# A change to a kernel

A Trainium2 kernel in Tile. Each change is traced through the code before it is run; then its result is given, and at the end why.

## The inputs

From the reference program:

~~~python
D_MODEL = 2048
BATCH = 1
SEQ = 256
DEPTH = 2
CHUNK = 64
Q_BLOCK = 128
HEAD_DIM = 128
N_HEADS = D_MODEL // HEAD_DIM
SB_HEADS = N_HEADS // 2
DIFF_HEADS = N_HEADS - SB_HEADS
SB_DIM = HEAD_DIM
DIFF_QK_DIM = HEAD_DIM // 2
DIFF_V_DIM = HEAD_DIM
ROT_DIM = DIFF_QK_DIM // 4
ROPE_THETA = 500000.0
SB_WIDTH = SB_HEADS * SB_DIM
DIFF_QK_WIDTH = DIFF_HEADS * 2 * DIFF_QK_DIM
DIFF_V_WIDTH = DIFF_HEADS * DIFF_V_DIM
MIX_WIDTH = SB_WIDTH + DIFF_V_WIDTH
IN_WIDTH = 3 * SB_WIDTH + 2 * DIFF_QK_WIDTH + DIFF_V_WIDTH
D_FF = (-(-8 * D_MODEL // 3) + 255) // 256 * 256
EPS = 1e-6
kernel_name = "stickbreak_diffattn_hybrid_encoder"
_drawn_inputs = setup_inputs
def setup_inputs(seed: int = 0) -> dict:
    key = jax.random.key(seed)
    ks = jax.random.split(key, 16)
    f32 = jnp.float32
    def nrm(k, shape, fan_in):
        return jax.random.normal(k, shape, f32) * (fan_in ** -0.5)
    def gain(k, shape):
        return 1.0 + 0.02 * jax.random.normal(k, shape, f32)
    return {
        "x": jax.random.normal(ks[0], (BATCH, SEQ, D_MODEL), f32),
        "w_in": nrm(ks[1], (DEPTH, D_MODEL, IN_WIDTH), D_MODEL),
        "w_o": nrm(ks[2], (DEPTH, MIX_WIDTH, D_MODEL), MIX_WIDTH),
        "sb_out_norm": gain(ks[3], (DEPTH, SB_HEADS, SB_DIM)),
        "diff_subln": gain(ks[4], (DEPTH, DIFF_HEADS, DIFF_V_DIM)),
        "lambda_q1": 0.1 * jax.random.normal(ks[5], (DEPTH, DIFF_QK_DIM), f32),
        "lambda_k1": 0.1 * jax.random.normal(ks[6], (DEPTH, DIFF_QK_DIM), f32),
        "lambda_q2": 0.1 * jax.random.normal(ks[7], (DEPTH, DIFF_QK_DIM), f32),
        "lambda_k2": 0.1 * jax.random.normal(ks[8], (DEPTH, DIFF_QK_DIM), f32),
        "pre_mix_norm": gain(ks[9], (DEPTH, D_MODEL)),
        "post_mix_norm": gain(ks[10], (DEPTH, D_MODEL)),
        "pre_ffn_norm": gain(ks[11], (DEPTH, D_MODEL)),
        "post_ffn_norm": gain(ks[12], (DEPTH, D_MODEL)),
        "w_gate": nrm(ks[13], (DEPTH, D_MODEL, D_FF), D_MODEL),
        "w_up": nrm(ks[14], (DEPTH, D_MODEL, D_FF), D_MODEL),
        "w_down": nrm(ks[15], (DEPTH, D_FF, D_MODEL), D_FF),
    }
def setup_inputs(seed=0):
    import zlib
    import numpy as np
    out = dict(_drawn_inputs(seed))
    spreads = {}
    factors = {'sb_out_norm': 3.381, 'diff_subln': 4.005, 'post_ffn_norm': 3.664}
    for name, (base, spread) in spreads.items():
        noise = np.random.default_rng([zlib.crc32(name.encode()), seed]).standard_normal(out[name].shape)
        drawn = base * np.exp(spread * noise) if base else spread * noise
        out[name] = __import__('jax').numpy.asarray(drawn.astype(out[name].dtype))
    for name, factor in factors.items():
        out[name] = (out[name] * factor).astype(out[name].dtype)
    return out
~~~

## The kernel

This version passes the check below. Parts that the changes do not touch are left out, as marked.

~~~python
import math
from contextlib import ExitStack
import concourse.bass as bass
import concourse.tile as tile
from concourse import mybir
from concourse._compat import with_exitstack
from concourse.masks import make_identity
F32 = mybir.dt.float32
F32R = mybir.dt.float32r
BF16 = mybir.dt.bfloat16
AF = mybir.ActivationFunctionType
ALU = mybir.AluOpType
AX = mybir.AxisListType
PSUM = bass.MemoryType.PSUM
P = 128
D = 2048
S = 256
L = 2
NT = S // P
KT = D // P
NH = 8
FF = 5632
CW = 512
EPS = 1e-6
NEG = -1e30
LOOKAHEAD = 4
PACE = 2
DEFER_ACT = 7
# ... lines 29 to 35 stand in the diff
SEVEN = (2, 4, 5, 6)
FIRST_SEVEN = (4, 6)
FIRST_ORDER = (0, 1, 3, 2, 7, 4, 6, 5)
FORM_AT = {1: 4, 2: 6, 4: 5, 5: 2}
DOWN_SEVEN = (3, 6, 9, 12, 15, 18)
WARM = 13
LEVEL = 232
EARLY = 4
X_BACK = 12
def lambda_init(layer):
    return 0.8 - 0.6 * math.exp(-0.3 * layer)
def weight_order():
    order = []
    def queue_pair(name, l, kp, c):
        order.append((name, l, kp, c))
        return len(order) - 1
    plan = []
    sevens, plain = set(), set()
    for l in range(L):
        lay = {"in": {}, "o": {}, "gate": {}, "up": {}, "down": {}}
        for n, (ca, cb) in enumerate(PAIRS):
            for kp in IN_ORDER if n else range(KT // 2):
                lay["in"][ca, kp] = queue_pair("w_in", l, kp, ca)
                lay["in"][cb, kp] = queue_pair("w_in", l, kp, cb)
                if kp in IN_NOW[l][n]:
                    plain.add(lay["in"][cb, kp])
        order_o = [(c, kp) for kp in KP_O for c in (0, 1)]
        order_o += [(c, kp) for c in (2, 3) for kp in range(KT // 2)]
        lay["order_o"] = order_o
        for c, kp in order_o:
            lay["o"][c, kp] = queue_pair("w_o", l, kp, c)
        for c in range(FF // CW):
            for kp in FIRST_ORDER if c == 0 else range(KT // 2):
                lay["gate"][c, kp] = queue_pair("w_gate", l, kp, c)
                lay["up"][c, kp] = queue_pair("w_up", l, kp, c)
                if kp in (FIRST_SEVEN if c == 0 else SEVEN):
                    sevens.add(lay["up"][c, kp])
        for half in range(2):
            for kp in range(FF // P // 2):
                for c in (2 * half, 2 * half + 1):
                    lay["down"][c, kp] = queue_pair("w_down", l, kp, c)
                if kp in DOWN_SEVEN:
                    sevens.add(lay["down"][2 * half + 1, kp])
        plan.append(lay)
    return order, plan, sevens, plain
def weights_laid_out(inputs):
    import numpy as np
    order = weight_order()[0]
    out = np.empty((len(order), P, 2 * CW), np.float32)
    for o, (name, l, kp, c) in zip(out, order):
        w = inputs[name][l, kp * 2 * P : (kp + 1) * 2 * P, c * CW : (c + 1) * CW]
        o[...] = w.reshape(2, P, CW).transpose(1, 0, 2).reshape(P, 2 * CW)
    return out
# ... lines 89 to 95 stand in the diff
        self.passing = self.more("passing")
        self.sums = self.more("sums")
        self.late = None
    def more(self, what):
        return self.tc.alloc_tile_pool(name=f"{self.name}_{what}", bufs=4, reuse_waits="tile")
    def end_of_sums(self):
        self.sums.release()
        self.sums = None
        self.late = self.more("late")
    def tile(self, *args, **kw):
        for tags, pool in ((self.PASSING, self.passing), (self.SUMS, self.sums), (self.LATE, self.late)):
            if kw["tag"] in tags:
                return pool.tile(*args, **kw)
        return self.lasting.tile(*args, **kw)
    def release(self):
        for pool in (self.late, self.passing, self.lasting):
            pool.release()
@with_exitstack
def kernel_body(
    ctx: ExitStack,
    tc: tile.TileContext,
    x: bass.AP,
    lambda_q1: bass.AP,
    lambda_k1: bass.AP,
    lambda_q2: bass.AP,
    lambda_k2: bass.AP,
    post_mix_norm: bass.AP,
    post_ffn_norm: bass.AP,
    rope: bass.AP,
    x_columns: bass.AP,
    gain_columns: bass.AP,
    weights_in_turn: bass.AP,
    out: bass.AP,
):
    nc = tc.nc
    const = ctx.enter_context(tc.tile_pool(name="const", bufs=1))
    small = ctx.enter_context(tc.tile_pool(name="small", bufs=4))
    wpool = ctx.enter_context(tc.tile_pool(name="wpool", bufs=1))
    ps = ctx.enter_context(tc.tile_pool(name="ps", bufs=1, space=PSUM))
    def acc_bank(name):
        return ps.tile([P, CW], F32, tag="acc", bufs=4, name=name)
    def bank(name):
        return ps.tile([P, CW], F32, tag="b", bufs=3, name=name)
    def last_bank(name):
        return ps.tile([P, CW], F32, tag="o", bufs=1, name=name)
    def four_banks(odd, names):
        makers = (bank, bank, bank, last_bank) if odd else (acc_bank,) * 4
        return [make(n) for make, n in zip(makers, names)]
# ... lines 144 to 148 left out
    def fetch(upto):
        while len(raws) < min(upto, len(stream)):
# ... lines 151 to 162 left out
            raw = wpool.tile([P, 2, CW], F32, tag="raw", bufs=4, name=f"raw{i}")
# ... lines 164 to 166 left out
    def summed(i):
        sums[i] = mix_raw[0].tile([P, 2, CW], F32, tag="T", bufs=mix_raw[2], name=f"T{i}")
        loads.append(nc.sync.dma_start(sums[i], stream[i]))
        nc.gpsimd.dma_start(sums[i][:, 0, :], stream[i - 1][:, 0, :], accum_op=ALU.add)
    mix_pool = [None]
    mix_raw = [None, 0, 0, 0]
    def mixed_weights(i):
        g, u = raws[i - 1], raws[i]
        hi = wpool.tile([P, 2, CW], F32R, tag="hi", bufs=6, name=f"hi{i}")
# ... lines 176 to 181 left out
        if i in plain:
            nc.vector.tensor_tensor(out=u[:, 0, :], in0=g[:, 0, :], in1=u[:, 0, :], op=ALU.add)
        split(hi, lo, u)
        t2 = u[:, 1, :]
        nc.vector.tensor_tensor(out=t2, in0=u[:, 0, :], in1=t2, op=ALU.add)
        nc.vector.tensor_tensor(out=g[:, 0, :], in0=t2, in1=g[:, 0, :], op=ALU.subtract)
        nc.vector.tensor_tensor(out=g[:, 1, :], in0=t2, in1=g[:, 1, :], op=ALU.add)
# ... lines 189 to 193 left out
    def feed(upto):
        fetch(upto)
        while fed[0] < min(upto, len(stream)):
# ... lines 197 to 202 left out
            hi = wpool.tile([P, 2, CW], F32R, tag="hi", bufs=6, name=f"hi{i}")
# ... lines 204 to 224 left out
    def load_x(t, h, src=None):
        cols = slice(h * D // 2, (h + 1) * D // 2)
# ... lines 227 to 241 left out
    spare = bank("spare")
# ... lines 243 to 246 left out
    ident = const.tile([P, P], F32, name="ident")
    make_identity(nc, ident)
# ... lines 249 to 253 left out
    lamsign = const.tile([P, L, 4], F32, name="lamsign")
    def late_constants(pool):
# ... lines 256 to 267 left out
        nc.vector.tensor_copy(ident16, ident)
        nc.gpsimd.memset(hidden, NEG)
# ... lines 270 to 272 left out
        nc.gpsimd.memset(lamsign, 1.0)
        lprod = pool.tile([P, 2, L * 64], F32, tag="t2", name="lprod")
        lsum = pool.tile([P, 2, L], F32, tag="t2", name="lsum")
        for i in range(2):
            nc.vector.tensor_tensor(out=lprod[:, i, :], in0=lams[:, 2 * i, :], in1=lams[:, 2 * i + 1, :], op=ALU.mult)
            nc.vector.tensor_reduce(
                out=lsum[:, i, :], in_=lprod[:, i, :].rearrange("p (l d) -> p l d", l=L), axis=AX.X, op=ALU.add
            )
        nc.scalar.activation(lsum, lsum, AF.Exp)
        for l in range(L):
            c0 = 80 + l * NH
            nc.vector.tensor_scalar_mul(gains[:, c0 : c0 + NH], gains[:, c0 : c0 + NH], 1.0 - lambda_init(l))
            for q in range(2):
                col = lamsign[:, l, 2 * q + 1 : 2 * q + 2]
# ... lines 287 to 290 left out
    nc.gpsimd.memset(eps, EPS)
    def rsqrt(dst, src, inv, nm):
        n = dst.shape[-1]
        m = small.tile([P, 2, 4], F32, tag="rsq", bufs=4, name=f"rsq_{nm}")
        u, ms = m[:, 0, 0:n], m[:, 1, 0:n]
        nc.scalar.activation(u, src, AF.Ln, scale=inv, bias=eps)
        nc.scalar.activation(dst, u, AF.Exp, scale=-0.5)
        nc.vector.tensor_scalar(out=ms, in0=src, scalar1=inv, scalar2=EPS, op0=ALU.mult, op1=ALU.add)
        nc.vector.tensor_tensor(out=u, in0=dst, in1=dst, op=ALU.mult)
        nc.vector.tensor_tensor(out=u, in0=u, in1=ms, op=ALU.mult)
        nc.vector.tensor_scalar(out=u, in0=u, scalar1=-0.5, scalar2=1.5, op0=ALU.mult, op1=ALU.add)
        nc.vector.tensor_tensor(out=dst, in0=dst, in1=u, op=ALU.mult)
    def transposed(t, g0, tiles, cols=range(4)):
        for cg in cols:
            pb = bank(f"xT_ps{t}_{cg}")
            for j in range(4):
                k = cg * 4 + j
                nc.tensor.transpose(pb[:, j * P : (j + 1) * P], x_part(t, k * P, P), ident)
            for j in range(4):
                k = cg * 4 + j
                rounded = nc.scalar.activation(
                    tiles[k][:, 0, t * P : (t + 1) * P], pb[:, j * P : (j + 1) * P], AF.Copy, scale=gains[:, g0 + k : g0 + k + 1]
                )
            for j in range(4):
                k = cg * 4 + j
                rest = nc.vector.scalar_tensor_tensor(
                    out=tiles[k][:, 1, t * P : (t + 1) * P],
                    in0=pb[:, j * P : (j + 1) * P],
                    scalar=gains[:, g0 + k : g0 + k + 1],
                    in1=tiles[k][:, 0, t * P : (t + 1) * P].bitcast(F32),
                    op0=ALU.mult,
                    op1=ALU.subtract,
                )
        return rounded, rest
    def x_tiles(nm):
        return [x_pool[0].tile([P, 2, S], F32R, tag="xT", bufs=KT, name=f"{nm}_{k}") for k in range(KT)]
    def inv_rms(t, pool, nm, parts=None):
        ss = small.tile([P, 1], F32, tag="ssx", name=f"ssx_{nm}_{t}")
        part = small.tile([P, 4], F32, tag="ssp", name=f"ssp_{nm}_{t}")
        for h in range(4):
            if parts is None:
                junk = pool.tile([P, CW], F32, tag="t2", name=f"junk_{nm}_{t}_{h}")
                nc.scalar.activation(junk, x_part(t, h * CW, CW), AF.Square, accum_out=part[:, h : h + 1])
            else:
                nc.scalar.activation(parts[h], parts[h], AF.Square, accum_out=part[:, h : h + 1])
        nc.vector.tensor_reduce(out=ss, in_=part, axis=AX.X, op=ALU.add)
        rs = small.tile([P, 3], F32, tag="rs", bufs=4, name=f"rs_{nm}_{t}")
        rsqrt(rs[:, 0:1], ss, 1.0 / D, f"{nm}_{t}")
# ... lines 339 to 346 stand in the diff
        running.append([clock[0] + n, gen])
# ... lines 348 to 356 stand in the diff
                except StopIteration:
                    running.remove(e)
    def run_until(done):
        while not done():
            tick()
    def unit(accs, stat, i, kp, toks, first, last, ahead=LOOKAHEAD):
        hi, lo = weights(i, ahead)
        for kk in range(2):
            tick()
            k = 2 * kp + kk
            for t in toks:
                st = stat[k]
                sh, sl = st[:, 0, t * P : (t + 1) * P], st[:, 1, t * P : (t + 1) * P]
                a = accs[t]
                nc.tensor.matmul(a, sh, hi[:, kk, :], start=first and kk == 0, stop=False)
                nc.tensor.matmul(a, sh, lo[:, kk, :], start=False, stop=False)
                nc.tensor.matmul(a, sl, hi[:, kk, :], start=False, stop=last and kk == 1)
    def evac_chunk(pool, acc, mg, ssm, gpost, c, t, nm):
        junk = pool.tile([P, CW], F32, tag="t2", name=f"jm_{nm}_{t}_{c}")
        nc.scalar.activation(junk, acc, AF.Square, accum_out=ssm[t][:, c : c + 1])
        if c % 2 == 0:
            mg[t, c // 2] = pool.tile([P, 2, CW], F32, tag="qk", bufs=4, name=f"mg_{nm}_{t}_{c}")
        m = mg[t, c // 2][:, c % 2, :]
        nc.vector.tensor_tensor(out=m, in0=acc, in1=gpost[:, c * CW : (c + 1) * CW], op=ALU.mult)
    def evac_sum(pool, acc, mg, ssm, gpost, c, t, nm):
        m = mg[t, c // 2][:, c % 2, :]
        nc.vector.tensor_tensor(out=m, in0=acc, in1=m, op=ALU.add)
        junk = pool.tile([P, CW], F32, tag="t2", name=f"jm_{nm}_{t}_{c}")
        nc.scalar.activation(junk, m, AF.Square, accum_out=ssm[t][:, c : c + 1])
        nc.vector.tensor_tensor(out=m, in0=m, in1=gpost[:, c * CW : (c + 1) * CW], op=ALU.mult)
    def rescale(mg, ssm, t, nm, then=None):
        tot = small.tile([P, 2], F32, tag="tot", name=f"tot_{nm}_{t}")
        nc.vector.tensor_reduce(out=tot[:, 0:1], in_=ssm[t], axis=AX.X, op=ALU.add)
        rsqrt(tot[:, 1:2], tot[:, 0:1], 1.0 / D, f"{nm}_{t}_p")
        for c in range(4):
            sl = x_part(t, c * CW, CW)
            nc.vector.scalar_tensor_tensor(
                out=sl, in0=mg[t, c // 2][:, c % 2, :], scalar=tot[:, 1:2], in1=sl, op0=ALU.mult, op1=ALU.add
            )
            if then is not None:
                then(t, c)
    def store(t, c):
        cols = slice(c * CW, (c + 1) * CW)
        nc.sync.dma_start(ov[t][:, cols], x_part(t, c * CW, CW))
    def norm_pair(pool, ob, mix, mixed, h0, gcol, nm):
        ss = small.tile([P, 4], F32, tag="oss", name=f"oss_{nm}")
        for i in range(4):
            junk = pool.tile([P, CW], F32, tag="t2", name=f"jo_{nm}_{i}")
            nc.scalar.activation(junk[:, 0:P], ob[:, i * P : (i + 1) * P], AF.Square, accum_out=ss[:, i : i + 1])
        yield
        rs = small.tile([P, 4], F32, tag="ors", name=f"ors_{nm}")
        rsqrt(rs, ss, 1.0 / P, nm)
        on = pool.tile([P, 4, P], F32, tag="t2", name=f"on_{nm}")
# ... lines 410 to 415 stand in the diff
            yield 1
        for j in range(2):
            mix[h0 + j] = pool.tile([P, 2, S], F32R, tag="mix" + nm[0], bufs=NH, name=f"mix_{nm}_{j}")
        pb = bank(f"oT_ps_{nm}")
        for i in range(4):
            nc.tensor.transpose(pb[:, i * P : (i + 1) * P], on[:, i, :], ident)
        for j in range(2):
            nc.scalar.activation(
                mix[h0 + j][:, 0, :], pb[:, j * S : (j + 1) * S], AF.Copy, scale=gains[:, gcol + j : gcol + j + 1]
            )
            nc.vector.scalar_tensor_tensor(
                out=mix[h0 + j][:, 1, :],
                in0=pb[:, j * S : (j + 1) * S],
                scalar=gains[:, gcol + j : gcol + j + 1],
                in1=mix[h0 + j][:, 0, :].bitcast(F32),
                op0=ALU.mult,
                op1=ALU.subtract,
            )
# ... lines 434 to 441 stand in the diff
            for j in range(2):
                cols = slice((2 * hp + j) * P, (2 * hp + j + 1) * P)
                w = st["w"][hp, j]
                o0 = ob[:, j * S : j * S + P]
                o1 = ob[:, j * S + P : (j + 1) * S]
                nc.tensor.matmul(o0, w[0], v[:, 0, cols], start=True, stop=True)
                nc.tensor.matmul(o1, w[1], v[:, 0, cols], start=True, stop=False)
                nc.tensor.matmul(o1, w[2], v[:, 1, cols], start=False, stop=True)
            yield
            h0 = g * 4 + 2 * hp
            g0 = (64 if kind == "sb" else 80) + l * NH + h0
            yield from norm_pair(pool, ob, mix, mixed, h0 + (0 if kind == "sb" else NH), g0, nm)
    def stick_weights(pool, l, g, st):
        q, k = st["q"], st["k"]
        for hp in range(2):
            nm = f"sb{l}_{g}_{hp}"
            while claims[0] or not clear(10):
                yield 1
            claims[0] += 1
            za, zb = bank(f"za_{nm}"), bank(f"zb_{nm}")
            za3 = za.rearrange("p (h q) -> p h q", h=2)
            zb3 = zb[:, 0:S].rearrange("p (h q) -> p h q", h=2)
            for j in range(2):
                h = 2 * hp + j
                nc.tensor.matmul(
                    za3[:, j, :], k[:, h, 0:P], q[:, h, :], start=j == 0, stop=False, skip_group_check=True
                )
                nc.tensor.matmul(
                    zb3[:, j, :], k[:, h, P:S], q[:, h, P:S], start=j == 0, stop=False, skip_group_check=True
                )
            mask = hidden.unsqueeze(1).to_broadcast([P, 2, P])
            nc.tensor.matmul(za3[:, :, 0:P], ident16, mask, start=False, stop=False, skip_group_check=True)
            nc.tensor.matmul(zb3, ident16, mask, start=False, stop=False, skip_group_check=True)
            a = pool.tile([P, 2 * (S + P)], F32, tag="a", bufs=2, name=f"a_{nm}")
            parts = ((za, a[:, 0 : 2 * S]), (zb[:, 0:S], a[:, 2 * S : 2 * S + S]))
            for z, a_ in parts:
                nc.scalar.activation(a_, z, AF.Abs)
            nc.scalar.activation(a, a, AF.Exp, scale=-1.0)
            yield
            nc.scalar.activation(a, a, AF.Ln, bias=1.0)
            for z, a_ in parts:
                nc.vector.scalar_tensor_tensor(out=a_, in0=z, scalar=0.0, in1=a_, op0=ALU.max, op1=ALU.add)
            yield
            ah = pool.tile([P, 2 * (S + P)], F32R, tag="ah", bufs=1, name=f"ah_{nm}")
            nc.scalar.activation(ah, a, AF.Copy)
            al = pool.tile([P, 2 * (S + P)], F32R, tag="al", bufs=1, name=f"al_{nm}")
            nc.vector.tensor_tensor(out=al, in0=a, in1=ah.bitcast(F32), op=ALU.subtract)
            yield
            yield
            for i, p in enumerate((ah, al)):
                pa, pb = p[:, 0 : 2 * S], p[:, 2 * S : 2 * S + S]
                nc.tensor.matmul(za, negtri, pa, start=False, stop=False, skip_group_check=True)
                nc.tensor.matmul(
# ... lines 495 to 501 stand in the diff
            claims[0] -= 1
            yield
            for j in range(2):
                st["w"][hp, j] = (
                    w[:, j * S : j * S + P],
# ... lines 507 to 585 stand in the diff
        rb = pool.tile([P, NH, 16], F32, tag="rb", bufs=1, name=f"rb_{nm}")
        def table(a, b):
            return rope_sb[:, t, a:b].unsqueeze(1).to_broadcast([P, NH, b - a])
        eng = nc.gpsimd
        eng.tensor_tensor(out=ra, in0=v16, in1=table(0, 16), op=ALU.mult)
        eng.tensor_tensor(out=rb[:, :, 0:8], in0=v16[:, :, 8:16], in1=table(16, 24), op=ALU.mult)
        eng.tensor_tensor(out=rb[:, :, 8:16], in0=v16[:, :, 0:8], in1=table(24, 32), op=ALU.mult)
        eng.tensor_tensor(out=v16, in0=ra, in1=rb, op=ALU.add)
    def opening(pool, accs, xT, stats, sums_of, settle):
        xr = []
        def load():
            kp = len(xr)
            xr.append(pool.tile([P, 2, S], F32, tag="tok", name=f"xr{kp}"))
            nc.sync.dma_start(xr[kp], x_columns[:, 2 * kp : 2 * kp + 2, :])
        def split(k):
            g, src = gains[:, k : k + 1], xr[k // 2][:, k % 2, :]
            nc.scalar.activation(xT[k][:, 0, :], src, AF.Copy, scale=g)
            nc.vector.scalar_tensor_tensor(
                out=xT[k][:, 1, :], in0=src, scalar=g, in1=xT[k][:, 0, :].bitcast(F32), op0=ALU.mult, op1=ALU.subtract
            )
        load()
        both = []
        for i in range(2):
            both.append((
                wpool.tile([P, 2, CW], F32, tag="raw", bufs=4, name=f"raw{i}"),
                wpool.tile([P, 2, CW], F32R, tag="hi", bufs=6, name=f"hi{i}"),
                wpool.tile([P, 2, CW], F32R, tag="lo", bufs=6, name=f"lo{i}"),
            ))
            raws.append(both[i][0])
        for kk in range(2):
            for i in range(2):
                loads.append(nc.sync.dma_start(raws[i][:, kk, :], stream[i][:, kk, :]))
        load()
        fetch(4)
        for kk in range(2):
            split(kk)
            for raw, hi, lo in both:
                nc.scalar.activation(hi[:, kk, :], raw[:, kk, :], AF.Copy)
                nc.vector.tensor_tensor(out=lo[:, kk, :], in0=raw[:, kk, :], in1=hi[:, kk, :].bitcast(F32), op=ALU.subtract)
        for i in range(2):
            ready[i] = both[i][1:]
        fed[0] = 2
        for kp in range(KT // 2):
            if kp:
                split(2 * kp)
                split(2 * kp + 1)
            if kp + 2 < KT // 2:
                load()
                fetch(2 * kp + 6)
            for part in ((0,), (1,)) if kp == KT // 2 - 1 else (range(NT),):
                eight_in(accs, xT, 0, PAIRS[0], kp, part, kp == 0, kp == KT // 2 - 1, 0)
# ... lines 637 to 640 left out
            if kp >= 4 and kp - 4 < len(IN_SEVEN):
                sums_of(IN_SEVEN[kp - 4])
    def first_stats(pool, rs):
        parts = []
        for t in range(NT):
            for h in range(0, 4, 2):
                for j in (h, h + 1):
                    parts.append(pool.tile([P, CW], F32, tag="mixd", bufs=NH, name=f"x0_{t}_{j}"))
                    nc.sync.dma_start(parts[-1], xv[t][:, j * CW : (j + 1) * CW])
                if t == 1 and h == 2:
                    late_constants(pool)
                    rs += [inv_rms(u, pool, "in0", parts[4 * u : 4 * u + 4]) for u in range(NT)]
                    scales(rs)
                yield
    def scales(rs):
        for t in range(NT):
            nc.vector.tensor_scalar_mul(rs[t][:, 1:2], rs[t][:, 0:1], 1.0 / math.sqrt(P))
            nc.vector.tensor_scalar_mul(rs[t][:, 2:3], rs[t][:, 0:1], 1.0 / 8.0)
    def eight_in(accs, xT, l, cc, kp, toks, first, last, ahead=LOOKAHEAD):
        ws = [weights(plan[l]["in"][c, kp], ahead) for c in cc]
        for kk in range(2):
            for t in toks:
                tick()
                st = xT[2 * kp + kk]
                stat = (st[:, 0, t * P : (t + 1) * P], st[:, 1, t * P : (t + 1) * P])
                for col, (hi, lo) in enumerate(ws):
                    product(accs[2 * t + col], stat, (hi[:, kk, :], lo[:, kk, :]), first and kk == 0, last and kk == 1)
    def pair_forms(pool, spool, bufs, tiles, kp, nm):
        f = pool.tile([P, 2, S], F32, tag="t2", name=f"f{nm}_{kp}")
        for kk in range(2):
            st = tiles[2 * kp + kk]
            nc.vector.tensor_tensor(out=f[:, kk, :], in0=st[:, 0, :].bitcast(F32), in1=st[:, 1, :].bitcast(F32), op=ALU.add)
        return token_sums(pool, spool, bufs, f[:, 0, 0:P], f[:, 1, 0:P], f[:, 0, P:S], f[:, 1, P:S], f"{nm}_{kp}")
    def mixer_in(pool, l, rs, xT, mix, mixed):
        heads = {}
        forms = {}
        mix_pool[0] = pool.sums
        def sums_of(kp):
            forms[kp] = pair_forms(pool, pool.sums, len(IN_SEVEN), xT, kp, f"in{l}")
        for n, cc in enumerate(PAIRS):
            banks = [acc_bank(f"in{l}_{c}_{t}") for t in range(NT) for c in cc]
            mine = IN_NOW[l][n]
            w, toks = None, {}
            def settle(t):
                with tc.high_priority(offset=URGENT):
                    for col, c in enumerate(cc):
                        kind, g = divmod(c, 2)
                        src = banks[2 * t + col]
# ... lines 689 to 695 stand in the diff
                            nc.scalar.activation(st["half"][:, t, :], src, AF.Copy, scale=rs[t][:, 0:1])
                            if t == 1:
                                st["v"] = st["half"]
                            continue
                        by = {0: 1, 1: 0, 3: 2, 4: 0}[kind]
                        tok = pool.tile([P, CW], F32, tag="tok", name=f"tok{l}_{c}_{t}")
                        nc.scalar.activation(tok, src, AF.Copy, scale=rs[t][:, by : by + 1])
                        if kind in (3, 4):
                            rotate(pool, tok, t, f"{l}_{c}_{t}")
                        toks[c, t] = tok
            def flip(c, toks):
# ... lines 707 to 713 stand in the diff
                for t in range(NT):
                    while not clear(2):
                        yield 1
                    pb = bank(f"qkT_ps{l}_{c}_{t}")
                    for j in range(4):
                        nc.tensor.transpose(pb[:, j * P : (j + 1) * P], toks[c, t][:, j * P : (j + 1) * P], ident)
                    nc.vector.tensor_copy(tT[:, :, t * P : (t + 1) * P], pb.rearrange("p (h q) -> p h q", h=4))
                    yield 1
                st[key + "done"] = True
                if "qdone" in st and "kdone" in st:
                    if kind < 3:
# ... lines 725 to 731 stand in the diff
            else:
                kps = IN_ORDER if n else tuple(range(KT // 2))
                extra = None
                burst[0] = clock[0] + 4 * kps.index(mine[0]) if mine and n else None
                for j, kp in enumerate(kps):
                    first, last = j == 0, j == len(kps) - 1
                    if n == 0 and 2 <= j < 2 + len(IN_SEVEN):
                        sums_of(IN_SEVEN[j - 2])
                    if kp in mine:
# ... lines 741 to 750 stand in the diff
                                burst[0] = clock[0] + 4 * (len(kps) - 1 - j) + 4 * IN_ORDER.index(IN_NOW[l][n + 1][0])
                            else:
                                pool.end_of_sums()
                        continue
                    if n == 0 and j < 2:
                        if j == 0:
                            for t in range(NT):
                                for kp in kps[:2]:
                                    eight_in(banks, xT, l, cc, kp, (t,), kp == kps[0], False)
                        continue
                    if first or last:
                        for t in range(NT):
                            eight_in(banks, xT, l, cc, kp, (t,), first, last)
                            if last:
                                settle(t)
                    else:
                        eight_in(banks, xT, l, cc, kp, range(NT), first, last)
                    if j == 0 and n == len(PAIRS) - 1:
                        xs[:] = [[pool.tile([P, D // 2], F32, tag="x", bufs=4, name=f"x{l}_{t}_{h}") for h in range(2)] for t in range(NT)]
                        with in_turn():
                            for t, h in ((0, 0), (0, 1), (1, 0), (1, 1)):
                                load_x(t, h, away[-1] if l else None)
            wait = 3
            for c in cc:
                if c // 2 not in (2, 5):
                    start(flip(c, toks), wait if c // 2 < 3 else wait + 6)
                    wait += 2
    def seven_in(banks, extra, sums, xT, l, cc, kp, first, last):
        hi, lo = weights(plan[l]["in"][cc[0], kp], LOOKAHEAD)
        m = weights(plan[l]["in"][cc[1], kp], LOOKAHEAD)
        seven_products(banks, extra, sums, *pair_blocks(xT, kp), hi, lo, m, first, last)
    def pair_blocks(tiles, kp):
        e, o = tiles[2 * kp], tiles[2 * kp + 1]
        return (e[:, 0, 0:P], e[:, 1, 0:P]), (o[:, 0, 0:P], o[:, 1, 0:P]), (o[:, 0, P:S], o[:, 1, P:S])
    def load_gain(pool, v, nm, gp=None):
        if gp is None:
            gp = pool.tile([P, D], F32, tag="gpost", bufs=1, name=f"gpost_{nm}")
        with in_turn():
            nc.sync.dma_start(gp, v.partition_broadcast(P))
        return gp
    def product(a, stat, moving, first, last):
        sh, sl = stat
        hi, lo = moving
        nc.tensor.matmul(a, sh, hi, start=first, stop=False)
        nc.tensor.matmul(a, sh, lo, start=False, stop=False)
        nc.tensor.matmul(a, sl, hi, start=False, stop=last)
    def token_sums(pool, spool, bufs, a11, a12, a21, a22, nm):
        s = pool.tile([P, 4, P], F32, tag="t2", name=f"s{nm}")
# ... lines 799 to 801 left out
        nc.vector.tensor_tensor(out=s[:, 3, :], in0=s[:, 1, :], in1=a12, op=ALU.add)
# ... lines 803 to 823 left out
    def shared_part(extra, w):
        p1, p6, p7, q5 = extra
        nc.scalar.copy(w[0], p1)
        nc.vector.tensor_tensor(out=w[1], in0=p6, in1=w[0], op=ALU.add)
        nc.vector.tensor_tensor(out=w[2], in0=p7, in1=w[1], op=ALU.add)
# ... lines 829 to 831 left out
    for l in range(L):
# ... lines 833 to 842 left out
        ssm = [small.tile([P, 4], F32, tag="ssm", name=f"ssm_o{l}_{t}") for t in range(NT)]
# ... lines 844 to 882 left out
        def pair_sums(kp):
            f = pool.tile([P, 2, S], F32, tag="t2", name=f"f{l}_{kp}")
            for kk in range(2):
                st = xT[2 * kp + kk]
                nc.vector.tensor_tensor(out=f[:, kk, :], in0=st[:, 0, :].bitcast(F32), in1=st[:, 1, :].bitcast(F32), op=ALU.add)
            forms[kp] = token_sums(pool, gu, len(SEVEN), f[:, 0, 0:P], f[:, 1, 0:P], f[:, 0, P:S], f[:, 1, P:S], f"{l}_{kp}")
        def eight(banks, c, kp, toks, first, last):
            g, u = weights(plan[l]["gate"][c, kp], LOOKAHEAD), weights(plan[l]["up"][c, kp], LOOKAHEAD)
            for kk in range(2):
                st = xT[2 * kp + kk]
                for t in toks:
                    tick()
                    stat = (st[:, 0, t * P : (t + 1) * P], st[:, 1, t * P : (t + 1) * P])
# ... lines 896 to 903 left out
        for c in range(FF // CW):
            banks = four_banks(c % 2, [f"c{q}_{l}_{c}" for q in ("11", "12", "21", "22")])
            mine = FIRST_SEVEN if c == 0 else SEVEN
            order = FIRST_ORDER if c == 0 else tuple(range(KT // 2))
# ... lines 908 to 928 left out
            for t, u in ((0, w[1]), (1, w[3])):
                nc.vector.tensor_tensor(out=sg[t], in0=banks[2 * t], in1=sg[t], op=ALU.add)
                nc.scalar.activation(sg[t], sg[t], AF.Silu, scale=rs[t][:, 0:1])
                nc.vector.tensor_tensor(out=u, in0=banks[2 * t + 1], in1=u, op=ALU.add)
                nc.vector.scalar_tensor_tensor(out=sg[t], in0=u, scalar=rs[t][:, 0:1], in1=sg[t], op0=ALU.mult, op1=ALU.mult)
            def flip(sg=sg, at=at, c=c):
                for t in range(NT):
                    pb = (bank if c % 2 else acc_bank)(f"actT_ps{l}_{c}_{t}")
                    for j in range(4):
                        nc.tensor.transpose(pb[:, j * P : (j + 1) * P], sg[t][:, j * P : (j + 1) * P], ident)
                    nc.scalar.copy(at[:, :, t * P : (t + 1) * P], pb.rearrange("p (k q) -> p k q", k=4))
                    yield 1
# ... lines 941 to 948 left out
        ssm = [small.tile([P, 4], F32, tag="ssm", name=f"ssm_d{l}_{t}") for t in range(NT)]
        nkp = FF // P // 2
        for half in range(2):
# ... lines 952 to 983 left out
            def down_seven(kp):
# ... lines 985 to 987 left out
                a11, a12, a22 = ((jh[:, kk, cols], jl[:, kk, cols]) for kk, cols in ((0, slice(0, P)), (1, slice(0, P)), (1, slice(P, S))))
# ... lines 989 to 1053 left out
def _rope_table():
# ... lines 1055 to 1058 left out
    return np.concatenate([cos, cos, -sin, sin], axis=1).astype(np.float32)
def kernel(**inputs):
# ... lines 1061 to 1070 left out
    for name, a in feeds:
        arrays[f"in_{name}_dram"] = a
        args.append(nc.dram_tensor(f"in_{name}_dram", a.shape, _mybir.dt.from_np(a.dtype), kind="ExternalInput").ap())
    for i, (shape, dtype) in enumerate(_OUTS):
        dt = _mybir.dt.from_np(_np.dtype(dtype))
        args.append(nc.dram_tensor(f"out_{i}_dram", shape, dt, kind="ExternalOutput").ap())
# ... lines 1077 to 1079 left out
    got = tuple(r.results[0][f"out_{i}_dram"] for i in range(len(_OUTS)))
    return got[0]
~~~

## The check

Each version is built for the chip and then run in the instruction-level simulator with its race detector on. The run must end, and the outputs must be finite and agree with the reference within bounds. A version can fail by a data race, a semaphore race, a deadlock, NaN or inf, wrong values, a read of memory that it has not written, or a refusal by the build. The simulator fills memory that was never written with NaN and refuses most reads of bytes that still belong to an earlier tile. Tile gives a tile its slot at its first write; tiles of one tag take their slots in the order in which the code first writes them, while other ready work may be reordered; a deadlock over slots is found when the kernel is built. The race detector takes semaphore waits and drains, with what follows from them, as order. Queue order serves between TensorE's matmuls and transposes, except in the row-tile case below; on another engine it does not order a compute instruction's write after an earlier compute instruction's read, whatever the distance. It also counts as data races, when nothing orders them, two engines on one PSUM bank and 32-partition quadrant, reads included; two matmuls from different row tiles of one tiling mode into one bank and quadrant; and two Pool instructions in which different Q7 cores both read or both write the same 16 partitions, the cores being counted from each operand's start partition. A wait on an engine's compute instruction covers its earlier compute instructions. Most reads of SBUF or PSUM bytes last written under another tensor's name are refused, padding included.

## Change 1, to the kernel above

~~~diff
--- before.py
+++ after.py
@@ -29,7 +29,7 @@
 URGENT = 50
 TAIL = 3
 KP_O = (4, 5, 6, 7, 0, 1, 2, 3)
-PAIRS = ((6, 8), (10, 7), (9, 11), (0, 2), (4, 1), (3, 5))
+PAIRS = ((6, 8), (10, 7), (9, 0), (11, 2), (1, 3), (4, 5))
 IN_SEVEN = (4, 5, 6)
 IN_ORDER = (0, 1, 4, 5, 6, 2, 3, 7)
 IN_NOW = (((), IN_SEVEN, IN_SEVEN, IN_SEVEN, IN_SEVEN, ()), (IN_SEVEN, IN_SEVEN, IN_SEVEN, IN_SEVEN, IN_SEVEN, ()))
@@ -89,7 +89,7 @@
 class Rooms:
     PASSING = ("a", "ah", "al", "w", "v", "ra", "rb")
     SUMS = ("Th", "Tl", "sh", "sl")
-    LATE = ("mixs", "x")
+    LATE = ("mixs", "x", "w_late")
     def __init__(self, tc, name):
         self.tc, self.name = tc, name
         self.lasting = self.more("lasting")
@@ -339,8 +339,8 @@
         return rs
     clock = [0]
     running = []
-    burst = [None, False]
-    claims = [0]
+    burst = [None]
+    claims = [0, 0]
     def clear(n):
         return burst[0] is None or clock[0] + n <= burst[0]
     def start(gen, n=1):
@@ -348,9 +348,7 @@
     def tick():
         clock[0] += 1
         for e in list(running):
-            if burst[1]:
-                e[0] += 1
-            elif e[0] <= clock[0]:
+            if e[0] <= clock[0]:
                 try:
                     n = next(e[1])
                     e[0] = clock[0] + (PACE if n is None else n)
@@ -410,6 +408,7 @@
         nc.vector.tensor_tensor(
             out=on, in0=ob.rearrange("p (i d) -> p i d", i=4), in1=rs.unsqueeze(2).to_broadcast([P, 4, P]), op=ALU.mult
         )
+        claims[1] -= 1
         yield
         yield
         while not clear(2):
@@ -434,8 +433,9 @@
             mixed.add(h0 + j)
     def attend(pool, kind, l, g, st, mix, mixed):
         for hp in range(2):
-            while (hp, 1) not in st["w"] or "v" not in st or not clear(4):
+            while (hp, 1) not in st["w"] or "v" not in st or claims[1] or not clear(4):
                 yield 1
+            claims[1] += 1
             nm = f"{kind}{l}_{g}_{hp}"
             ob = ps.tile([P, CW], F32, tag="o", bufs=1, name=f"o_{nm}")
             v = st["v"]
@@ -495,7 +495,8 @@
                     za3[:, :, P:S], negone, pb.rearrange("p (h q) -> p h q", h=2), start=False, stop=i == 1, skip_group_check=True
                 )
                 nc.tensor.matmul(zb[:, 0:S], negtri, pb, start=False, stop=i == 1, skip_group_check=True)
-            w = pool.tile([P, 2 * (S + P)], F32, tag="w", bufs=3, name=f"w_{nm}")
+            tag = "w_late" if (g, hp) == (1, 1) else "w"
+            w = pool.tile([P, 2 * (S + P)], F32, tag=tag, bufs=1 if tag != "w" else 3, name=f"w_{nm}")
             nc.scalar.activation(w[:, 0 : 2 * S], za, AF.Exp)
             nc.scalar.activation(w[:, 2 * S : 2 * S + S], zb[:, 0:S], AF.Exp)
             yield
@@ -507,79 +508,80 @@
                     w[:, j * S + P : (j + 1) * S],
                     w[:, 2 * S + j * P : 2 * S + (j + 1) * P],
                 )
-    def diff_weights(pool, l, g, st):
+    def diff_weights(pool, l, g, st, j):
         q, k = st["q"], st["k"]
         for hp in range(2):
-            w = pool.tile([P, 2 * (S + P)], F32, tag="w", bufs=3, name=f"pT_{l}_{g}_{hp}")
-            for j in range(2):
-                h = 2 * hp + j
-                nm = f"df{l}_{g}_{h}"
-                while claims[0] or not clear(4):
-                    yield 1
-                claims[0] += 1
-                sc = [bank(f"s{m}_{nm}") for m in range(2)]
+            h = 2 * hp + j
+            nm = f"df{l}_{g}_{h}"
+            while claims[0] or not clear(4):
+                yield 1
+            claims[0] += 1
+            sc = [bank(f"s{m}_{nm}") for m in range(2)]
+            for qt in range(2):
+                for m in range(2):
+                    r = slice(m * 64, (m + 1) * 64)
+                    nc.tensor.matmul(
+                        sc[m][:, qt * P : qt * P + (qt + 1) * P],
+                        q[r, h, qt * P : (qt + 1) * P],
+                        k[r, h, 0 : (qt + 1) * P],
+                        start=True,
+                        stop=True,
+                    )
+            mx = small.tile([P, 4], F32, tag="mx", name=f"mx_{nm}")
+            for m in range(2):
+                blk = sc[m][0:64, 0 : S + S].rearrange("p (b c) -> p b c", c=64)[:, 1:6:4, :]
+                nc.vector.memset(blk, NEG)
                 for qt in range(2):
-                    for m in range(2):
-                        r = slice(m * 64, (m + 1) * 64)
-                        nc.tensor.matmul(
-                            sc[m][:, qt * P : qt * P + (qt + 1) * P],
-                            q[r, h, qt * P : (qt + 1) * P],
-                            k[r, h, 0 : (qt + 1) * P],
-                            start=True,
-                            stop=True,
-                        )
-                mx = small.tile([P, 4], F32, tag="mx", name=f"mx_{nm}")
-                for m in range(2):
-                    blk = sc[m][0:64, 0 : S + S].rearrange("p (b c) -> p b c", c=64)[:, 1:6:4, :]
-                    nc.vector.memset(blk, NEG)
-                    for qt in range(2):
-                        nc.vector.tensor_reduce(
-                            out=mx[:, 2 * qt + m : 2 * qt + m + 1],
-                            in_=sc[m][:, qt * P : qt * P + (qt + 1) * P],
-                            axis=AX.X,
-                            op=ALU.max,
-                            negate=True,
-                        )
-                yield
-                e = pool.tile([P, 2, S + P], F32, tag="a", bufs=2, name=f"e_{nm}")
-                sm = small.tile([P, 4], F32, tag="sm", name=f"sm_{nm}")
-                for m in range(2):
-                    for qt in range(2):
-                        c = 2 * qt + m
-                        nc.scalar.activation(
-                            e[:, m, qt * P : qt * P + (qt + 1) * P],
-                            sc[m][:, qt * P : qt * P + (qt + 1) * P],
-                            AF.Exp,
-                            bias=mx[:, c : c + 1],
-                            accum_out=sm[:, c : c + 1],
-                        )
-                yield
-                claims[0] -= 1
-                nc.vector.reciprocal(sm, sm)
-                nc.vector.tensor_tensor(out=sm, in0=sm, in1=lamsign[:, l, :], op=ALU.mult)
+                    nc.vector.tensor_reduce(
+                        out=mx[:, 2 * qt + m : 2 * qt + m + 1],
+                        in_=sc[m][:, qt * P : qt * P + (qt + 1) * P],
+                        axis=AX.X,
+                        op=ALU.max,
+                        negate=True,
+                    )
+            yield
+            e = pool.tile([P, 2, S + P], F32, tag="a", bufs=2, name=f"e_{nm}")
+            sm = small.tile([P, 4], F32, tag="sm", name=f"sm_{nm}")
+            for m in range(2):
                 for qt in range(2):
-                    cs = slice(qt * P, qt * P + (qt + 1) * P)
-                    nc.vector.tensor_scalar_mul(e[:, 0, cs], e[:, 0, cs], sm[:, 2 * qt : 2 * qt + 1])
-                    nc.vector.scalar_tensor_tensor(
-                        out=e[:, 0, cs],
-                        in0=e[:, 1, cs],
-                        scalar=sm[:, 2 * qt + 1 : 2 * qt + 2],
-                        in1=e[:, 0, cs],
-                        op0=ALU.mult,
-                        op1=ALU.add,
+                    c = 2 * qt + m
+                    nc.scalar.activation(
+                        e[:, m, qt * P : qt * P + (qt + 1) * P],
+                        sc[m][:, qt * P : qt * P + (qt + 1) * P],
+                        AF.Exp,
+                        bias=mx[:, c : c + 1],
+                        accum_out=sm[:, c : c + 1],
                     )
-                yield
-                yield
-                while not clear(2):
-                    yield 1
-                tp = bank(f"pT_{nm}")
-                for b in range(3):
-                    nc.tensor.transpose(tp[:, b * P : (b + 1) * P], e[:, 0, b * P : (b + 1) * P], ident)
-                wj = w[:, j * (S + P) : (j + 1) * (S + P)]
-                nc.vector.tensor_copy(wj, tp[:, 0 : S + P])
+            yield
+            claims[0] -= 1
+            nc.vector.reciprocal(sm, sm)
+            nc.vector.tensor_tensor(out=sm, in0=sm, in1=lamsign[:, l, :], op=ALU.mult)
+            for qt in range(2):
+                cs = slice(qt * P, qt * P + (qt + 1) * P)
+                nc.vector.tensor_scalar_mul(e[:, 0, cs], e[:, 0, cs], sm[:, 2 * qt : 2 * qt + 1])
+                nc.vector.scalar_tensor_tensor(
+                    out=e[:, 0, cs],
+                    in0=e[:, 1, cs],
+                    scalar=sm[:, 2 * qt + 1 : 2 * qt + 2],
+                    in1=e[:, 0, cs],
+                    op0=ALU.mult,
+                    op1=ALU.add,
+                )
+            yield
+            yield
+            while not clear(2):
                 yield 1
-                st["w"][hp, j] = tuple(wj[:, b * P : (b + 1) * P] for b in range(3))
-        st["scored"] = True
+            tp = bank(f"pT_{nm}")
+            for b in range(3):
+                nc.tensor.transpose(tp[:, b * P : (b + 1) * P], e[:, 0, b * P : (b + 1) * P], ident)
+            if hp not in st["pT"]:
+                st["pT"][hp] = pool.tile([P, 2 * (S + P)], F32, tag="w", bufs=3, name=f"pT_{l}_{g}_{hp}")
+            w = st["pT"][hp]
+            wj = w[:, j * (S + P) : (j + 1) * (S + P)]
+            nc.vector.tensor_copy(wj, tp[:, 0 : S + P])
+            yield 1
+            st["w"][hp, j] = tuple(wj[:, b * P : (b + 1) * P] for b in range(3))
+        st["scored"] += 1
     def rotate(pool, tok, t, nm):
         v16 = tok.rearrange("p (h d) -> p h d", d=64)[:, :, 0:16]
         ra = pool.tile([P, NH, 16], F32, tag="ra", bufs=1, name=f"ra_{nm}")
@@ -689,7 +691,7 @@
                         if w is not None:
                             src = w[:, 2 * t + col, :]
                             nc.vector.tensor_tensor(out=src, in0=banks[2 * t + col], in1=src, op=ALU.add)
-                        st = heads.setdefault((kind // 3, g), {"w": {}})
+                        st = heads.setdefault((kind // 3, g), {"w": {}, "pT": {}, "scored": 0})
                         if kind in (2, 5):
                             if t == 0:
                                 st["half"] = pool.tile([P, NT, CW], F32, tag="v", bufs=2, name=f"v{l}_{c}")
@@ -707,7 +709,7 @@
                 kind, g = divmod(c, 2)
                 st = heads[kind // 3, g]
                 before = {(0, 0): (1, 0), (0, 1): (1, 1)}.get((kind // 3, g))
-                while before and "scored" not in heads[before]:
+                while before and heads[before]["scored"] < 2:
                     yield 1
                 key = "q" if kind in (0, 3) else "k"
                 tT = st[key] = pool.tile([P, 4, S], F32, tag="qk", bufs=4, name=f"{key}T{l}_{c}")
@@ -725,7 +727,8 @@
                         start(stick_weights(pool, l, g, st))
                         start(attend(pool, "sb", l, g, st, mix, mixed))
                     else:
-                        start(diff_weights(pool, l, g, st))
+                        for j in range(2):
+                            start(diff_weights(pool, l, g, st, j), 1 + 3 * j)
                         start(attend(pool, "df", l, g, st, mix, mixed))
             if n == 0 and l == 0:
                 opening(pool, banks, xT, first_stats(pool, rs), sums_of, settle)
@@ -741,10 +744,9 @@
                         if extra is None:
                             assert claims[0] == 0
                             extra = four_banks(True, [f"{q}_in{l}_{n}" for q in ("p1", "p6", "p7", "q5")])
-                            burst[1] = True
                         seven_in(banks, extra, forms[kp], xT, l, cc, kp, kp == mine[0], kp == mine[-1])
                         if kp == mine[-1]:
-                            burst[:] = None, False
+                            burst[0] = None
                             w = pool.tile([P, 4, CW], F32, tag="gpost", bufs=1, name=f"w{l}_{n}")
                             shared_part(extra, [w[:, i, :] for i in range(4)])
                             if n + 1 < len(PAIRS) and IN_NOW[l][n + 1]:
~~~

### Trace

**Step 1. Hunks in order.**
- `PAIRS`: which two 512-column chunks share a pass; touches the `acc` banks and the weight order.
- `Rooms.LATE` gains `"w_late"`.
- `burst` shrinks to one element; `claims` gets a second counter.
- `tick` no longer freezes the generators.
- `norm_pair` and `attend` take and give `claims[1]` around PSUM tag `o` (bufs=1).
- `stick_weights`: the tile for (g, hp) = (1, 1) uses tag `w_late`, bufs=1.
- `diff_weights`: one generator per j; the `w` tile is made at the first copy; `scored` counts to 2.
- `settle`/`flip`: new dictionary keys; the gate is `heads[before]["scored"] < 2`.
- The starts, and the burst bookkeeping in `mixer_in`.

**Step 2. Chunk mapping.** With `kind, g = divmod(c, 2)`, the passes are:
- n0: df0 q and k
- n1: df0 v, df1 q
- n2: df1 k, sb0 q
- n3: df1 v, sb0 k
- n4: sb1 q and k
- n5: sb0 v, sb1 v

All of 0 to 11 occur once. `weight_order` and `weights_laid_out` both read `PAIRS`, so host layout and kernel stream stay aligned. `plain` marks `cb`, and `seven_in` takes its sum from `cc[1]`: same position. Scales go by kind, not by position.

**Step 3. Can a `KeyError` or a missing pool occur?** `heads[(1,0)]` exists after n0 and `heads[(1,1)]` after n1; the sb0 and sb1 flips start after n2 and n4. `setdefault` supplies `pT` and `scored` on first creation. `w_late` needs `pool.late`. `end_of_sums` runs in n4 at `mine[-1]`, since `IN_NOW[l][5]` is empty. sb1's q and k settle at the end of n4, so its stick generator comes later. `mixs` waits for v from n5. The pool exists.

**Step 4. Does removing the freeze let a generator take a bank while `extra` holds all three `b` and the one `o`?** For n>=1, `burst[0]` is the clock at which kp=4 begins: two kps of four ticks, `4 * kps.index(4)` = 8. Once the clock passes it, `clear(n)` is false for n>=1. Bank takers are flip (`clear(2)`), stick (`clear(10)`), diff scores (`clear(4)`), diff transposes (`clear(2)`), attend (`clear(4)`) and the `norm_pair` transpose (`clear(2)`). None passes until `burst[0] = None` after the last seven and after `shared_part` is emitted. Other steps in that span are SBUF work.

**Step 5. Are earlier holders finished by then?** PACE is 2.
- Stick claims at c, then steps at c+2, +4, +6, +8, and `claims[0] -= 1` at c+10; `clear(10)` covers it.
- Diff claims at c, Exp at c+2, releases at c+4; covered.
- Attend writes `ob` at c, squares at c+2, its last read is `on` at c+4, followed by `claims[1] -= 1`; covered.

The tick at the burst clock runs inside the preceding `eight_in`, so `assert claims[0] == 0` holds.

**Step 6. Layer 1, n=0** has `burst[0]` None while its sevens run, so `clear` is always true there. The generators that `mixer_in` starts come only after the n0 loop. Whether earlier stages leave one running stands in left-out lines; the printed ones show none.

**Step 7. Tag `a` (bufs=2) with split diff generators.** Let 0 be the end of the sevens, with the next burst at 20 (`4*3 + 4*2`). Flips run at 1 and 2, see completion at 3, and start j0 at 4 and j1 at 7.
- j0 claims at 4, makes e at 6, releases at 8, transposes at 12, claims again at 13, makes e at 15, releases at 17, and reaches its transpose at 21: blocked.
- j1 claims at 8, makes e at 10, transposes at 16; at 17 `clear(4)` needs 21 <= 20, so it waits.

At most two are live, and one e is pending over the burst. Its Exp has already been emitted, so the score banks do not depend on the blocked transpose.

**Step 8. Could stick be a third holder?** That would be a cycle: za/zb need `a`, `a` needs an e transpose, and the transpose needs a bank queued behind `extra`. sb0's k flip comes at n3 end + 3, window tick 15, then 16; it starts stick at 18, where `clear(10)` fails. In the window after n4's sevens, j0 (earlier in `running`) transposes its pending e at tick 1 and j1 claims at 1. j1 makes e at 3 and releases at 5, when stick claims. Live tiles: j1's e and stick's a, two. No burst follows, since n4 leaves `burst[0]` None and n5 has no `mine`. The cycle does not form.

**Step 9. Tag `w` (bufs=3).** First writes: df0 hp0, df0 hp1, df1 hp0, df1 hp1, sb0 hp0, sb0 hp1, sb1 hp0. df0's v settles in n1 and df1's in n3, so their attends need nothing from n5. df1 hp1's attend follows about tick 11 of the last window. The sb0 and sb1 tiles must live until v of n5: three in `w`, and the fourth in `w_late`. Exact fit, no wait cycle.

Is the lazy `pT` tile shared properly? j0 reaches the hp=0 copy at 12, j1 at 16; for hp=1, j0 at tick 1 and j1 at 9. Whichever comes first creates it, and each fills its own 384 columns. `attend` tests only `(hp, 1)` although it reads both j. j0 is ahead each time, and is gated identically, so `st["w"][hp, 0]` is there. This is the tightest ordering.

**Step 10. `qk` (bufs=4).** sb0 q joins df0 q, k and df1 q, and df0 is scored by tick 10 of the window after n2's sevens, before that flip. Then df1 k and sb0 k: four live. sb1 q and k wait for df1 scored 2, reached at 10; their flips start at 15 and 17. Four again.

**Step 11. `tok` (4) and `v` (2).** n2 settles four toks; df1 q's two were flipped right after the n2 sevens. n4 settles four; sb0 k's two were flipped at 15 and 16 of the earlier window. sb v0 and v1 need both `v` slots, whose df readers come before n5 ends. All fit.

**Step 12. `o`, `ah`, `al`.** `claims[1]` admits one attend from `ob` to its last read. `ah`/`al` live inside a `claims[0]` holding, so sb0 and sb1 cannot overlap in them. `on` lives in `t2` with at most two attends pending, below four.

**Step 13. Hardware rules.** The operands of the diff matmuls, the memset and the reductions are unchanged. sc[0] and sc[1] are separate banks, so the two row tiles do not meet in one; the Trainium skill's PSUM page makes that the dangerous case. The order of every PSUM reader follows from tile dependencies.

**Step 14. Space.** `w_late` adds 768 fp32 = 3072 bytes per partition in the late pool. The total cannot be formed, because the sizes of `sums` and of later pools are left out.

**Step 15. Weighing.** No certain fault was found. Remaining risks are the unseen space total, a leftover generator at layer 1's n0, and slot timing. The riskiest new access is attend's read of `st["w"][hp, 0]`, closed by `start(diff_weights(pool, l, g, st, j), 1 + 3 * j)` with the traced ticks. The bank risk is closed by `clear`. The forecast is a pass.

Verdict before the run: it passes the check (chance of passing: 82 in 100).

### Result

The version passed the check.

## Why change 1 passed

A near version deadlocked:

~~~text
DeadlockException: Deadlock detected!
Tile o_sb0_1_0_2949 (needed by I-2950, InstMatmult from kernel.py::445) is waiting for a slot of tag 'o' of pool 'ps' (bufs=1); all of that tag's slots are held by o_sb0_0_0_2942.
Tile hi110_3279 (needed by I-3280, InstActivation from kernel.py::204) is waiting for a slot of tag 'hi' of pool 'wpool' (bufs=6); all of that tag's slots are held by hi104_3073, hi105_3127, hi106_3163, hi107_3203, hi108_3221, hi109_3261.
Tile raw114_3349 (needed by I-3350, InstDMACopy from kernel.py::164) is waiting for a slot of tag 'raw' of pool 'wpool' (bufs=4); all of that tag's slots are held by raw110_3277, raw111_3295, raw112_3313, raw113_3331.
[cut]
~~~

From that version to this one:

~~~diff
--- before.py
+++ after.py
@@ -341,5 +341,5 @@
     running = []
     burst = [None]
-    claims = [0]
+    claims = [0, 0]
     def clear(n):
         return burst[0] is None or clock[0] + n <= burst[0]
@@ -409,4 +409,5 @@
             out=on, in0=ob.rearrange("p (i d) -> p i d", i=4), in1=rs.unsqueeze(2).to_broadcast([P, 4, P]), op=ALU.mult
         )
+        claims[1] -= 1
         yield
         yield
@@ -433,6 +434,7 @@
     def attend(pool, kind, l, g, st, mix, mixed):
         for hp in range(2):
-            while (hp, 1) not in st["w"] or "v" not in st or not clear(4):
+            while (hp, 1) not in st["w"] or "v" not in st or claims[1] or not clear(4):
                 yield 1
+            claims[1] += 1
             nm = f"{kind}{l}_{g}_{hp}"
             ob = ps.tile([P, CW], F32, tag="o", bufs=1, name=f"o_{nm}")
~~~

The tightest place is PSUM tag `o`, with `bufs=1`. The trace places both stick-breaking v chunks in the last pass, so the attends of sb group 0 and group 1 become ready together. Each attend writes `ob`, yields, squares it, yields again, and reads it last in the `on` multiply.

Without the second counter, both attends pass their wait. Group 1's matmuls then enter the code before group 0's squares and `on` multiply. Tag order puts `o_sb0_1_0` behind `o_sb0_0_0`, whose release depends on those later reads.

The near version's message names exactly this pair. I-2950, an `InstMatmult`, needs `o_sb0_1_0_2949` while `o_sb0_0_0_2942` holds the only slot. The waits on `hi` and `raw` likely follow from the stalled stream. The full cycle is cut from the message. From the code it likely closes through tag `t2`: group 1's junk tiles, written by squares that need its `ob`, stand before group 0's `on` tile in that tag, and `on` is the last read that frees group 0's `ob`.

The fix differs only in `claims[1]`: tested in the `while`, raised before `ob` is made, and lowered once the `on` multiply has been emitted. The next `ob` is therefore first written after every reader of the previous one stands in the code.

The slot rule comes from the check and the message, the ordering from the code. Tile found the deadlock while building, so the near version gives no program for a chip.

The trace in hindsight. Step 12 decided it: `claims[1]` admits one attend "from `ob` to its last read". Step 5 supplies the count, recounted as write at c, squares at c+2, `on` and release at c+4. Step 12 did not follow the pair of sb attends to the deadlock that the near run shows. The pass settles, for the build and the simulator, the unformed space total of step 14 and the possible leftover generator of step 6, both resting on left-out lines.

To carry over. When generators that share a one-slot PSUM tag can become ready together, check that a claim spans from the tile's first write to the emission of its last read, across every `yield`.
